# Transformer layer with gated feed-forwards, neighborhood attention and Hyena long convolution

A Trainium2 kernel in raw Bass, and a series of changes to it. Each change is traced through the code, then its result is given.

Weight tiles stream into a ring of four slots; the scalar engine writes each unit's high half to `ring_hi`, the pool engine writes the low half to `ring_lo`, and the tensor engine forms each product of a ring tile with three matmuls in `mm3`. The layer runs a gated feed-forward block, then a mixer that combines windowed attention with a Fourier-domain long convolution, then a second feed-forward block, each followed by `layer_norm`. The eight PSUM banks `ps[0]` to `ps[7]` are reused from stage to stage, with `ps[6]` and `ps[7]` also named `MEAN` and `VAR`. Each engine has its own instruction stream, and counting semaphores order every handover of a slot, buffer or bank. Some counters, such as `m_made`, are preset to 2, so that the first two turns of a two-set loop need no earlier reader.

## The inputs

The reference program's inputs, by name, type and shape:

~~~text
x: float32 [1, 512, 1024]
ln1_g: float32 [1, 1024]
ln1_b: float32 [1, 1024]
ffn1_w1: float32 [1, 1024, 2816]
ffn1_w3: float32 [1, 1024, 2816]
ffn1_w2: float32 [1, 2816, 1024]
w_in: float32 [1, 1024, 5120]
b_gate: float32 [1, 2048]
na_rpb: float32 [1, 8, 15, 31]
hy_short_w: float32 [1, 3, 1536]
hy_short_b: float32 [1, 1536]
hy_filt_w1: float32 [1, 33, 64]
hy_filt_b1: float32 [1, 64]
hy_filt_w2: float32 [1, 64, 64]
hy_filt_b2: float32 [1, 64]
hy_filt_w3: float32 [1, 64, 2048]
hy_filt_b3: float32 [1, 2048]
hy_filt_freq: float32 [1, 64]
hy_bias: float32 [1, 2, 512]
w_pa: float32 [1, 512, 1024]
w_pb: float32 [1, 512, 1024]
w_out: float32 [1, 1024, 1024]
ln2_g: float32 [1, 1024]
ln2_b: float32 [1, 1024]
ffn2_w1: float32 [1, 1024, 2816]
ffn2_w3: float32 [1, 1024, 2816]
ffn2_w2: float32 [1, 2816, 1024]
ln3_g: float32 [1, 1024]
ln3_b: float32 [1, 1024]
~~~

## The kernel

This version passes the check below. Parts that the changes do not touch are left out, as marked.

~~~python
from contextlib import ExitStack
import numpy as np
import concourse.bass as bass
from concourse import mybir
F32 = mybir.dt.float32
F32R = mybir.dt.float32r
ALU = mybir.AluOpType
ACT = mybir.ActivationFunctionType
AX = mybir.AxisListType
P = 128
D_MODEL, SEQ, D_FF = 1024, 512, 2816
GRID_W, KW, KH = 64, 16, 8
ROWS = SEQ // GRID_W
HEADS, HEAD_DIM = 8, 64
HY_WIDTH, HY_ORDER, EMB, HID = 512, 2, 33, 64
DEPTH = 1
ALPHA = (2 * DEPTH) ** 0.25
LN_EPS = 1e-5
DT = D_MODEL // P
FT = D_FF // P
CT = HY_WIDTH // P
TT = SEQ // P
HALF = SEQ // 2
UP_W = DT * P
DOWN_K = FT // 2
DOWN_W = DOWN_K * P
SLOTS = 4
UP_UNITS, DOWN_UNITS = 2 * FT, 2 * DT
FFN_UNITS = UP_UNITS + DOWN_UNITS
FFN_SLOTS = UP_UNITS + 2 * DOWN_UNITS
U_HYENA, U_Q, U_K, U_V, U_MIX, U_OUT = 0, 3 * CT, 4 * CT, 5 * CT, 6 * CT, 6 * CT + 3 * DT
MIX_UNITS = U_OUT + DT
RESIDUAL_TILES = DT
C_LN = 0
C_GATE = C_LN + 6 * DT
C_SW = C_GATE + 2 * DT
C_SB = C_SW + 9 * CT
C_HB = C_SB + 3 * CT
N_PARAM = C_HB + HY_ORDER * CT
SEG = (KH - 1) * (2 * KW - 1) + 2 * KW
BLOCKS = GRID_W // KW
KEYS = 2 * P
MASKED = -1e30
MAGIC = 1.5 * 2 ** 23
TWO_PI_PARTS = (6.28125, 0.0019350051879882812, 3.019916050561733e-07)
class Steps:
    def __init__(self, eng, sem):
        self.eng, self.sem, self.n, self.turn, self.first = eng, sem, 0, None, 0
    def then(self, ins):
        ins.then_inc(self.sem, 1)
        self.n += 1
        self.eng.wait_ge(self.sem, self.n if self.turn is None else self.turn + self.n)
    def loop(self, i, per_turn):
        self.turn, self.first, self.per_turn = i * per_turn, self.n, per_turn
    def end(self, turns):
        assert self.n - self.first == self.per_turn, (self.n - self.first, self.per_turn)
        self.n = self.first + turns * self.per_turn
        self.turn = None
def build(nc, xT, params, up1, down1, mix_units, up2, down2, ident, dft, feat, filt1, filt2, filt_cols,
          filt3, decay, rpb_seg, na_mask, out):
    with ExitStack() as ctx:
        base = (nc.sbuf_base + 63) // 64 * 64
        KB = 1024
        def at(name, shape, dt, offset):
            return nc.alloc_sbuf_tensor_at(name, shape, dt, offset=base + offset)
        def sem(name):
            return ctx.enter_context(nc.semaphore(name))
# ... lines 68 to 82 left out
        R = fixed + 3712 + 576
# ... lines 84 to 140 left out
        ps = [ctx.enter_context(nc.psum_tensor(f"ps{n}", [P, SEQ], F32)) for n in range(8)]
        MEAN, VAR = ps[6], ps[7]
# ... lines 143 to 157 left out
        dve_step, pool_step, act_step = sem("dve_step"), sem("pool_step"), sem("act_step")
        hid_mm, arg_ready, hid_ready, ones_row = sem("hid_mm"), sem("arg_ready"), sem("hid_ready"), sem("ones_row")
        dft_hi_ready, dft_ready = sem("dft_hi_ready"), sem("dft_ready")
        proj_freed, pad_ready, conv_ready = sem("proj_freed"), sem("pad_ready"), sem("conv_ready")
        w_f3_ready, filt_mm, taps_made, taps_hi_ready, taps_ready = (
            sem("w_f3_ready"), sem("filt_mm"), sem("taps_made"), sem("taps_hi_ready"), sem("taps_ready"))
        energy_ready, energy_mm, energy_eps, energy_std, scale_ready = (
            sem("energy_ready"), sem("energy_mm"), sem("energy_eps"), sem("energy_std"), sem("scale_ready"))
        spec_mm, spec_half, spec_freed = sem("spec_mm"), sem("spec_half"), sem("spec_freed")
        zt_ready, z_hi_ready, z_ready = sem("zt_ready"), sem("z_hi_ready"), sem("z_ready")
        sin_products, spec_made, spec_hi_ready, spec_ready = (
            sem("sin_products"), sem("spec_made"), sem("spec_hi_ready"), sem("spec_ready"))
        inv_mm, inv_ready, gated = sem("inv_mm"), sem("inv_ready"), sem("gated")
        yb_hi_ready, yb_ready = sem("yb_hi_ready"), sem("yb_ready")
        qk_ready, vt_ready, v_mm, v_ready = sem("qk_ready"), sem("vt_ready"), sem("v_mm"), sem("v_ready")
        bias_ready, score_mm, scored, max_ready, exp_ready, prob_ready = (
            sem("bias_ready"), sem("score_mm"), sem("scored"), sem("max_ready"), sem("exp_ready"),
            sem("prob_ready"))
        pt_mm, pt_ready, pv_mm, ya_hi_ready, ya_ready = (
            sem("pt_mm"), sem("pt_ready"), sem("pv_mm"), sem("ya_hi_ready"), sem("ya_ready"))
        gates_ready, m_made, m_hi_ready, m_ready = (
            sem("gates_ready"), sem("m_made"), sem("m_hi_ready"), sem("m_ready"))
        SHIFT_TILES = 4
        SHIFT_AFTER = (6, 5, 6)
        UNIT0 = {"ffn1": 0, "mix": FFN_UNITS, "ffn2": FFN_UNITS + MIX_UNITS}
        SLOT0 = {"ffn1": 0, "mix": FFN_SLOTS, "ffn2": FFN_SLOTS + MIX_UNITS}
        def pad_of(n):
            return u_pad1 if n >= 8 and n % 2 == 0 else u_pad
        AHEAD = 3
        def used(phase, slots):
            return SLOTS + SLOT0[phase] + slots
        block = ctx.enter_context(nc.Block())
        @block.sync
        def _(sp):
            for q in range(4):
                sp.dma_start(y[:, 2 * q:2 * q + 2, :], xT[:, 2 * q:2 * q + 2, :]).then_inc(x_loaded[q], 16)
                if q < 2:
                    sp.dma_start(raw[:, q, 0:UP_W], up1[q]).then_inc(raw_loaded[q], 16)
# ... lines 196 to 206 left out
            def ffn(up, down, u0):
                skip = 2 if u0 == 0 else 0
                units(up[skip:], UP_W, UP_UNITS - skip, u0 + skip)
                units(down, DOWN_W, DOWN_UNITS, u0 + UP_UNITS)
# ... lines 211 to 228 left out
        def _(pool):
# ... lines 230 to 236 left out
            def square_adds(n):
                for d in range(1, DT - 1):
                    pool.wait_ge(squared, n * DT + d + 1)
                    other = squares[:, 0, :] if d == 1 else square_sum[:]
                    if d > 1:
                        pool.wait_ge(square_added, n * (DT - 2) + d - 1)
                    pool.tensor_tensor(square_sum[:], other, squares[:, d % 2, :], ALU.add
                                       ).then_inc(square_added, 1)
            def up_units(n, unit0):
                with pool.Fori(0, n // SLOTS) as i:
                    for s in range(SLOTS):
                        split(s, UP_W, s % 2, i * SLOTS + (unit0 + s))
            def down_units(unit0):
                with pool.Fori(0, DOWN_UNITS // 2) as i:
                    for s in range(2):
                        split(2 * s, DOWN_W, s, i * 2 + (unit0 + s))
# ... lines 253 to 256 left out
            mix_lo_done = [0]
            def mix_lo(n):
                while mix_lo_done[0] <= n:
                    m = mix_lo_done[0]
                    split(m % SLOTS, UP_W, m % 2, u0 + m)
                    mix_lo_done[0] += 1
            def energy_tile(n):
                t, sq = n % TT, tap_sq[n % 2]
                pool.wait_ge(taps_hi_ready, 2 * n + 2)
                if t == 0 and n:
                    pool.wait_ge(energy_mm, 1)
                for way in range(2):
                    if t == 0 and way == 0:
                        continue
                    first = sq[:, 0, :] if t == 0 else energy[:]
                    if not (n == 0 and way == 1):
                        pool.wait_ge(energy_ready, 2 * n + way - 1 - (n // TT))
                    pool.tensor_tensor(energy[:], first, sq[:, way, :], ALU.add).then_inc(energy_ready, 1)
            def sin_terms(o, kt):
                zs = spec_z[:, kt, 1]
                if kt == 0:
                    pool.wait_ge(spec_freed, 12 + 4 * o)
                if o or kt:
                    pool.wait_ge(spec_made, 2 * (2 * o + kt))
                pool.tensor_tensor(prod[1][:], zs, spec_k[o][:, kt, 1], ALU.mult).then_inc(sin_products, 1)
                pool.tensor_tensor(zs, zs, spec_k[o][:, kt, 0], ALU.mult).then_inc(sin_products, 1)
            mix_lo(3)
            pool.wait_ge(mixer_loaded, 48)
            pool.wait_ge(dft_hi_ready, 1)
            pool.tensor_tensor(dft_lo[:], dft_raw[:], dft_hi[:].bitcast(F32), ALU.subtract).then_inc(dft_ready, 1)
            for n in range(2 * TT):
                mix_lo(AHEAD + (n if n <= TT else (n + TT) // 2))
                energy_tile(n)
            mix_lo(AHEAD + TT + 2)
            for o in range(HY_ORDER):
                sin_terms(o, 0)
                mix_lo((12, 17)[o])
                sin_terms(o, 1)
                mix_lo((15, 19)[o])
            mix_lo(U_MIX + 3)
            pool.wait_ge(na_loaded, 32)
            pool.wait_ge(gated, 2 * CT)
            for h in range(HEADS):
# ... lines 300 to 310 left out
                last.then_inc(bias_ready, 1)
            up_units(MIX_UNITS - U_MIX - 4, u0 + U_MIX + 4)
            square_adds(1)
            up_units(UP_UNITS, UNIT0["ffn2"])
# ... lines 315 to 317 left out
        def _(pe):
            def mm3(out_ps, lhs_hi, lhs_lo, rhs_hi, rhs_lo, start, stop, **kw):
                pe.matmul(out_ps, lhs_hi, rhs_hi, start=start, stop=False, **kw)
                pe.matmul(out_ps, lhs_hi, rhs_lo, start=False, stop=False, **kw)
                return pe.matmul(out_ps, lhs_lo, rhs_hi, start=False, stop=stop, **kw)
            def tile_of(slot, k):
                a = slot * UP_W + k * P
                return ring_hi[:, a:a + P], ring_lo[:, a:a + P]
            def unit_times(slot, out_ps, mov_hi, mov_lo, tiles=DT, first=0, start=True, stop=True):
                for k in range(tiles):
                    w_hi, w_lo = tile_of(slot, k + first)
                    last = mm3(out_ps, w_hi, w_lo, mov_hi(k), mov_lo(k), start and k == 0,
                               stop and k == tiles - 1)
                return last
# ... lines 332 to 342 left out
            def ffn_up(f, unit0, x_count):
                def turn(i, parts_of_turn):
                    for s in parts_of_turn:
                        if s % 2 == 0:
                            pe.wait_ge(up_freed, i * 2 + (f * FT + s // 2 + 1))
                        pe.wait_ge(unit_lo, i * SLOTS + (unit0 + s + 1))
                        unit_times(s, ps[s][:], *x_tile).then_inc(ring_freed, 1)
                pe.wait_ge(up_freed, f * FT + 1)
                first_pair(unit0, x_count)
                turn(0, (2, 3))
                with pe.Fori(1, FT // 2) as i:
                    turn(i, range(SLOTS))
            def ffn_down(f, r0, unit0):
# ... lines 356 to 372 left out
                if f == 0:
                    pe.wait_ge(hid_ready, 1)
                    pe.matmul(ps[7][0:HID, :], w_f2[:], hid1[:], start=True, stop=True).then_inc(hid_mm, 1)
                out_tile(DT - 2)
                out_tile(DT - 1)
            def shift_sum(n):
                pe.wait_ge(y_summed, n + 1)
                pe.matmul(MEAN[:], mean_of[:], y_sum[:], start=True, stop=True).then_inc(shift_mm, 1)
            def layer_norm(n):
                pe.wait_ge(c_summed, n + 1)
                pe.matmul(MEAN[:], mean_of[:], y_sum[:], start=True, stop=False)
                pe.wait_ge(res_freed, 2 + (n + 1) * DT)
                pe.matmul(MEAN[:], mean_of[:], y[:, DT - 1, :], start=False, stop=True).then_inc(mean_ready, 1)
                pe.wait_ge(square_added, (n + 1) * (DT - 2))
                pe.matmul(VAR[:], mean_of[:], square_sum[:], start=True, stop=False)
                pe.wait_ge(squared, (n + 1) * DT)
                pe.matmul(VAR[:], mean_of[:], squares[:, 1, :], start=False, stop=True).then_inc(var_ready, 1)
            pe.wait_ge(mean_set, 3)
            ffn_up(0, 0, 0)
            pe.wait_ge(filt_loaded, 64)
            pe.matmul(ps[7][0:HID, :], w_f1[:], feat_sb[:], start=True, stop=True).then_inc(hid_mm, 1)
            ffn_down(0, 0, UP_UNITS)
            layer_norm(0)
            u0 = UNIT0["mix"]
            def project(n):
                pe.wait_ge(proj_freed, n + 1)
                pe.wait_ge(unit_lo, u0 + n + 1)
                unit_times(n % SLOTS, ps[n % 2][:], *x_tile).then_inc(ring_freed, 1)
            def filter_tile(n):
# ... lines 402 to 404 left out
                if n == TT:
                    pe.wait_ge(spec_freed, 4)
                tokens = hid[:, t * P:(t + 1) * P]
                for way in range(2):
                    col = (way * HY_ORDER + o) * HY_WIDTH
                    last = pe.matmul(ps[2 + 2 * (n % 2) + way][:], tokens, w_f3[:, col:col + HY_WIDTH],
                                     start=True, stop=True)
                last.then_inc(filt_mm, 1)
            def spectrum(v0, src, kinds):
# ... lines 414 to 420 left out
                                hi, lo = (w[:, 2 * rs + odd, t, kt * P:(kt + 1) * P] for w in (dft_hi, dft_lo))
                                s_hi, s_lo = src(rs, 2 * odd + t)
                                last = mm3(ps[2 + 2 * rs + odd][:], hi, lo, s_hi, s_lo, t == 0, t == 1)
                        last.then_inc(spec_mm, 1)
            taps = lambda rs, t: (taps_hi[:, rs, t, :], taps_lo[:, rs, t, :])
            z_of = lambda rs, t: (zy_hi[:, t, :], zy_lo[:, t, :])
            def energy_sum(o):
                pe.wait_ge(energy_ready, (2 * TT - 1) * (o + 1))
                for c in range(CT):
                    last = pe.matmul(ps[7][:, o * CT + c:o * CT + c + 1], energy[:, c * P:(c + 1) * P], mean_of[:, 0:1],
                                     start=True, stop=True)
                last.then_inc(energy_mm, 1)
            def turn_z(o):
                for t in range(TT):
                    if t >= 2:
                        pe.wait_ge(z_ready, o * TT + t - 1)
                    if o == 0 and t == 1:
                        pe.wait_ge(energy_eps, 1)
                    for c in range(CT):
                        last = pe.transpose(ps[6 + t % 2][:, c * P:(c + 1) * P],
                                            parts[o][:, c, t * P:(t + 1) * P], eye[:])
                    last.then_inc(zt_ready, 1)
            def inverse(o, kt):
                for rs in range(2):
                    pe.wait_ge(spec_ready, 4 * o + 2 * kt + rs + 1)
                    for c in range(CT):
                        cols = slice(c * P, (c + 1) * P)
                        for odd, mat in ((0, 4 + rs), (1, 1 + 2 * rs)):
                            a = 2 * rs + odd
                            first = kt == 0 and odd == 0 and rs == 0
                            last = mm3(ps[2 + c][:, odd * HALF:(odd + 1) * HALF],
                                       zy_hi[:, a, cols], zy_lo[:, a, cols],
                                       dft_hi[:, mat, kt, :], dft_lo[:, mat, kt, :],
                                       first, kt == 1 and rs == 1, skip_group_check=True)
                        if kt == 1 and rs == 1:
                            last.then_inc(inv_ready, 1)
                    if kt == 0:
# ... lines 458 to 460 left out
            pe.wait_ge(ones_row, 1)
            pe.wait_ge(hid_ready, 2)
            pe.wait_ge(w_f3_ready, 1)
            filter_tile(0)
# ... lines 465 to 469 left out
            pe.wait_ge(dft_ready, 1)
            pe.wait_ge(taps_ready, TT)
            spectrum(0, taps, 2)
            energy_sum(0)
# ... lines 474 to 479 left out
            pe.wait_ge(conv_ready, CT)
            pe.wait_ge(taps_ready, 2 * TT)
            spectrum(4, taps, 2)
            energy_sum(1)
            FILL = (((7, 8, 9), (10,), (11,)), ((12, 13, 14), (15,), (16, 17, 18, 19)))
# ... lines 485 to 508 left out
            def score(h):
                if h >= 2:
                    pe.wait_ge(scored, 2 * (h - 1))
                row = slice((h % 2) * HEAD_DIM, (h % 2 + 1) * HEAD_DIM)
                for b in range(BLOCKS):
                    q = qT[row, h // 2, b * P:(b + 1) * P]
                    bank, col = ps[2 * (h % 2) + b // 2], (b % 2) * KEYS
                    if b < 3:
                        last = pe.matmul(bank[:, col:col + KEYS], q, kT[row, h // 2, b * P:(b + 2) * P],
                                         start=True, stop=True)
                    else:
                        pe.matmul(bank[:, col:col + P], q, kT[row, h // 2, 3 * P:4 * P], start=True, stop=True)
                        last = pe.matmul(bank[:, col + P:col + KEYS], q, kT[row, h // 2, 0:P],
                                         start=True, stop=True)
                    if b % 2:
                        last.then_inc(score_mm, 1)
# ... lines 525 to 533 left out
            def values(h):
                if h % 2 == 0 and h >= 4:
                    pe.wait_ge(ya_ready, h // 2 - 1)
                for b in range(BLOCKS):
                    if b % 2 == 0:
                        pe.wait_ge(pt_ready, 2 * h + b // 2 + 1)
                    out_ps = ps[6 + (h // 2) % 2][(h % 2) * HEAD_DIM:(h % 2 + 1) * HEAD_DIM, b * P:(b + 1) * P]
                    for n in range(2):
                        col = (b % 2) * KEYS + n * P
                        last = pe.matmul(out_ps, v_sb[:, (b + n) % 4, h * HEAD_DIM:(h + 1) * HEAD_DIM],
                                         probsT[:, b // 2, col:col + P], start=n == 0, stop=n == 1)
                    if b % 2:
                        last.then_inc(pv_mm, 1)
            pe.wait_ge(v_ready, 4)
            pe.wait_ge(qk_ready, 2 * CT)
            score(0)
            score(1)
            for h in range(HEADS):
                turn_probs(h)
                if h + 2 < HEADS:
                    score(h + 2)
                values(h)
            ya_t = (lambda k: ya_hi[:, k, :], lambda k: ya_lo[:, k, :])
            yb_t = (lambda k: yb_hi[:, k, :], lambda k: yb_lo[:, k, :])
            with pe.Fori(0, 2) as i:
                for d in range(4):
                    b0 = 4 - 4 * (d % 2)
                    pe.wait_ge(m_made, i * 4 + (d + 1))
                    for m in range(3):
                        n = 3 * d + m
                        pe.wait_ge(unit_lo, i * 12 + (u0 + U_MIX + n + 1))
                        if m < 2:
                            last = unit_times(n % SLOTS, ps[b0 + m][:], *x_tile)
                        else:
                            pe.wait_ge(ya_ready, CT)
                            pe.wait_ge(yb_ready, CT)
                            unit_times(n % SLOTS, ps[b0 + 2][:], *ya_t, tiles=CT)
                            last = unit_times(n % SLOTS, ps[b0 + 3][:], *yb_t, tiles=CT, first=CT)
                        last.then_inc(ring_freed, 1)
            for d in range(DT):
                if d == 0:
                    pe.wait_ge(m_made, 2 + DT - 1)
                pe.wait_ge(res_freed, RESIDUAL_TILES + d + 1)
                pe.wait_ge(unit_lo, u0 + U_OUT + d + 1)
                for k in range(DT):
                    if d == 0:
                        pe.wait_ge(m_ready, k + 1)
                    w_hi, w_lo = tile_of(d % SLOTS, k)
                    last = mm3(ps[4 + d % 2][:], w_hi, w_lo, m_hi[:, k, :], m_lo[:, k, :], k == 0, k == DT - 1)
                last.then_inc(ring_freed, 1)
                if d == SHIFT_AFTER[1] - 1:
                    shift_sum(1)
            layer_norm(1)
# ... lines 587 to 590 left out
        def _(act):
# ... lines 592 to 596 left out
            def unit_hi_of(width, slot, raw_slot, nth_load, slots_taken):
                act.wait_ge(raw_loaded[raw_slot], nth_load * 16)
                act.wait_ge(ring_freed, slots_taken)
                act.activation(ring_hi[:, slot * UP_W:slot * UP_W + width], raw[:, raw_slot, 0:width],
                               ACT.Copy).then_inc(unit_hi, 1)
            def up_hi(phase, n, i=0):
                unit_hi_of(UP_W, n % SLOTS, n % 2, i * 2 + (UNIT0[phase] // 2 + n // 2 + 1),
                           i * 4 + (SLOT0[phase] + n + 1))
            def down_hi(phase, n, i=0):
                unit_hi_of(DOWN_W, 2 * (n % 2), n % 2, i + ((UNIT0[phase] + UP_UNITS) // 2 + n // 2 + 1),
                           i * 4 + (SLOT0[phase] + UP_UNITS + 2 * (n + 1)))
            mix_hi_done = [0]
            def mix_hi(n):
                while mix_hi_done[0] <= min(n, MIX_UNITS - 1):
                    up_hi("mix", mix_hi_done[0])
                    mix_hi_done[0] += 1
            def ffn_up(f):
                phase = ("ffn1", "ffn2")[f]
                def tile(j, p, i):
                    act.wait_ge(ring_freed, i * 4 + used(phase, 2 * j + 2))
                    act.activation(act_gate[p], ps[2 * p][:], ACT.Silu).then_inc(gate_ready, 1)
                    act.wait_ge(up_freed, i * 2 + (2 + f * FT + j + 1))
                    act.activation(h_hi[:, i * 2 + j, :], h_prod[p], ACT.Copy).then_inc(h_hi_ready, 1)
                with act.Fori(0, FT // 2 - 1) as i:
                    for p in range(2):
                        up_hi(phase, 2 * p + AHEAD, i)
                        up_hi(phase, 2 * p + AHEAD + 1, i)
                        tile(p, p, i)
                up_hi(phase, UP_UNITS - 1)
                tile(FT - 2, 0, 0)
                down_hi(phase, 0)
                tile(FT - 1, 1, 0)
                down_hi(phase, 1)
                if f == 0:
                    act.wait_ge(arg_ready, 1)
                    act.activation(hid1[:], arg[:], ACT.Sin).then_inc(hid_ready, 1)
                with act.Fori(0, DOWN_UNITS // 2 - 1) as i:
                    for s in range(2):
                        down_hi(phase, 2 + s, i)
                if f == 0:
                    act.wait_ge(arg_ready, 2)
                    act.activation(hid[0:HID, :], arg[:], ACT.Sin).then_inc(hid_ready, 1)
            def layer_norm(n, last):
                for d in range(DT):
                    if d < SHIFT_AFTER[n]:
                        act.wait_ge(shifted, sum(SHIFT_AFTER[:n]) + d + 1)
                    else:
                        act.wait_ge(res_freed, 2 + n * DT + d + 1)
                    if d >= 2:
                        act.wait_ge(square_added, n * (DT - 2) + max(d - 2, 1))
                    act.activation(squares[:, d % 2, :], y[:, d, :], ACT.Square).then_inc(squared, 1)
                    if d == DT - 2:
                        act.activation(one[:], mean_of[:, 0:1], ACT.Sqrt)
                        if n == 0:
                            mix_hi(1)
                        if n == 1:
                            up_hi("ffn2", 0)
                            up_hi("ffn2", 1)
                act.wait_ge(mean_ready, n + 1)
                act.activation(offset_sq[:], MEAN[:], ACT.Square).then_inc(offset_ready, 1)
                act.wait_ge(var_eps, n + 1)
                act.activation(rstd[:], rstd[:], ACT.Sqrt).then_inc(std_ready, 1)
                if n == 0:
                    mix_hi(3)
                if n == 1:
                    up_hi("ffn2", 2)
                for d in range(DT):
                    b = par[:, (2 * n + 1) * DT + d:(2 * n + 1) * DT + d + 1]
                    act.wait_ge(scaled, n * DT + d + 1)
                    if last:
                        act.activation(y[:, d, :], y[:, d, :], ACT.Identity, bias=b).then_inc(final_ready, 1)
                    else:
                        act.activation(x_hi[:, d, :], y[:, d, :], ACT.Identity, bias=b).then_inc(x_hi_ready, 1)
            split_x((0,))
# ... lines 671 to 702 left out
            def tap_hi(n):
# ... lines 704 to 706 left out
                if n >= 2:
                    act.wait_ge(energy_ready, 2 * (n - 1) - 1 - (n - 2) // TT)
                act.activation(taps_hi[:, :, n % TT, :], tap_pm[n % 2][:], ACT.Copy).then_inc(taps_hi_ready, 1)
                act.activation(tap_sq[n % 2][:], tap_pm[n % 2][:], ACT.Square).then_inc(taps_hi_ready, 1)
            def spec_evac(v0):
                for v in range(v0, v0 + 4):
                    act.wait_ge(spec_mm, v + 1)
                    if v >= 1:
                        act.wait_ge(spec_freed, v)
                    act.activation(half_spec[:], ps[2 + 2 * (v % 2)][:], ACT.Copy).then_inc(spec_half, 1)
# ... lines 717 to 747 left out
            for o in range(HY_ORDER):
# ... lines 749 to 751 left out
                if o == 0:
                    act.wait_ge(energy_eps, 1)
                    act.activation(kernel_scale[:], kernel_scale[:], ACT.Sqrt).then_inc(energy_std, 1)
                spec_evac(8 + 4 * o)
# ... lines 756 to 767 left out
            for n in range(CT):
# ... lines 769 to 773 left out
                act.sem_inc(proj_freed, 1)
            mix_hi(U_MIX + 3)
            for g in range(TT):
                act.wait_ge(v_mm, g + 1)
# ... lines 778 to 794 left out
                    exp_scores(h + 2)
                if h % 2:
                    c = h // 2
                    act.wait_ge(pv_mm, 2 * (h + 1))
                    act.activation(by_block(ya_hi, c), ps[6 + c % 2][:].rearrange(
                        "p (b r w) -> p b r w", b=BLOCKS, w=KW), ACT.Copy).then_inc(ya_hi_ready, 1)
            for d in range(DT):
                mix_hi(U_MIX + 3 * d + 2 + AHEAD)
                act.wait_ge(ring_freed, used("mix", U_MIX + 3 * (d + 1)))
                b0 = 4 - 4 * (d % 2)
                for br, dst in ((0, gate_a), (1, gate_b)):
                    col = C_GATE + br * DT + d
                    last = act.activation(dst[:, d % 2, :], ps[b0 + br][:], ACT.Sigmoid, bias=par[:, col:col + 1])
                last.then_inc(gates_ready, 1)
                act.wait_ge(m_made, 2 + d + 1)
                act.activation(m_hi[:, d, :], gate_a[:, d % 2, :], ACT.Copy).then_inc(m_hi_ready, 1)
            mix_hi(MIX_UNITS - 1)
            layer_norm(1, False)
            ffn_up(1)
            layer_norm(2, True)
        @block.vector
        def _(dve):
            step = Steps(dve, dve_step)
            dve.memset(mean_of[:], 1.0 / D_MODEL).then_inc(mean_set, 1)
            dve.memset(hid[HID:HID + 1, :], 1.0).then_inc(ones_row, 1)
            dve.memset(u_pad[:, 0:1], 0.0).then_inc(mean_set, 1)
            dve.memset(u_pad[:, SEQ + 1:SEQ + 2], 0.0).then_inc(mean_set, 1)
            dve.sem_inc(up_freed, 2)
            dve.sem_inc(res_freed, 2)
            dve.sem_inc(m_made, 2)
            dve.sem_inc(proj_freed, 2)
            def ffn_up(f):
                with dve.Fori(0, FT // 2) as i:
                    for p in range(2):
                        dve.wait_ge(gate_ready, i * 2 + (f * FT + p + 1))
                        dve.tensor_tensor(h_prod[p], act_gate[p], ps[2 * p + 1][:], ALU.mult
                                          ).then_inc(up_freed, 1)
                        dve.wait_ge(h_hi_ready, i * 2 + (f * FT + p + 1))
                        dve.tensor_tensor(h_lo[:, i * 2 + p, :], h_prod[p], h_hi[:, i * 2 + p, :].bitcast(F32),
                                          ALU.subtract).then_inc(h_ready, 1)
            def residual(r0, scale, phase, slot0, slots):
                n = r0 // RESIDUAL_TILES
                S = SHIFT_AFTER[n]
                for d in range(DT):
# ... lines 839 to 855 left out
                    if d == S - 1:
# ... lines 857 to 861 left out
                        for e in range(S):
                            dve.tensor_tensor(y[:, e, :], y[:, e, :], shift[:], ALU.subtract).then_inc(shifted, 1)
                        dve.wait_ge(shifted, sum(SHIFT_AFTER[:n + 1]))
                        for e in range(S, DT):
                            last = dve.scalar_tensor_tensor(y[:, e, :], x_lo[:, e, :].bitcast(F32), scale,
# ... lines 867 to 881 left out
            def layer_norm(n, eps, last):
                def centre(d):
                    step.then(dve.tensor_tensor(y[:, d, :], y[:, d, :], MEAN[:], ALU.subtract))
                dve.wait_ge(squared, (n + 1) * DT)
                dve.wait_ge(offset_ready, n + 1)
                for d in range(2):
                    centre(d)
                dve.wait_ge(var_ready, n + 1)
                dve.scalar_tensor_tensor(rstd[:], VAR[:], eps, offset_sq[:], ALU.add, ALU.subtract
                                         ).then_inc(var_eps, 1)
                for d in range(2, 4):
                    centre(d)
                dve.wait_ge(std_ready, n + 1)
                step.then(dve.reciprocal(rstd[:], rstd[:]))
                def low(d):
                    dve.wait_ge(x_hi_ready, (n + 1) * DT + d + 1)
                    b = par[:, (2 * n + 1) * DT + d:(2 * n + 1) * DT + d + 1]
                    dve.scalar_tensor_tensor(x_lo[:, d, :], y[:, d, :], b, x_hi[:, d, :].bitcast(F32),
                                             ALU.add, ALU.subtract).then_inc(x_ready, 1)
                for d in range(DT):
                    g = par[:, 2 * n * DT + d:2 * n * DT + d + 1]
                    dve.scalar_tensor_tensor(y[:, d, :], y[:, d, :], g, rstd[:], ALU.mult, ALU.mult
                                             ).then_inc(scaled, 1)
                    if d + 4 < DT:
                        centre(d + 4)
                    if d >= 1 and not last:
                        low(d - 1)
                if not last:
                    low(DT - 1)
            def sin_argument(n):
# ... lines 912 to 919 left out
                pi = 3.1415925
                dve.tensor_scalar(arg[:], arg[:], pi, -pi, ALU.min, ALU.max).then_inc(arg_ready, 1)
            for d in range(DT):
                dve.wait_ge(x_hi_ready, d + 1)
# ... lines 924 to 927 left out
            residual(0, 2 * ALPHA, "ffn1", UP_UNITS, 4)
            layer_norm(0, 4 * LN_EPS, False)
            def short_conv(n):
                part, c = n // CT, n % CT
                dst = parts[part][:, c, :].rearrange("p (two s) -> p s two", two=2)
                dve.wait_ge(pad_ready, 2 * n + 2)
                for tap in (0, 2):
                    col = C_SW + tap * 3 * CT + n
                    src = pad_of(n)[:, tap:tap + SEQ].rearrange("p (s two) -> p s two", two=2)
                    last = dve.scalar_tensor_tensor(dst, src, par[:, col:col + 1], dst, ALU.mult, ALU.add)
                    if tap == 0:
                        step.then(last)
                last.then_inc(conv_ready, 1)
            def sum_filters():
                dve.wait_ge(mixer_loaded, 48)
                w = HY_ORDER * HY_WIDTH
                step.then(dve.tensor_tensor(w_f3[:, 0:w], w_f3[:, 0:w], w_f3[:, w:], ALU.add))
                dve.scalar_tensor_tensor(w_f3[:, w:], w_f3[:, w:], -2.0, w_f3[:, 0:w], ALU.mult, ALU.add
                                         ).then_inc(w_f3_ready, 1)
            def tap_tile(n):
                t, pm = n % TT, tap_pm[n % 2]
                dve.wait_ge(filt_mm, n + 1)
                b0 = 2 + 2 * (n % 2)
                if n >= 2:
                    dve.wait_ge(taps_ready, n - 1)
                    dve.wait_ge(taps_hi_ready, 2 * (n - 1))
                dve.tensor_tensor(pm[:, 0, :], decay_sb[:, t, :], ps[b0][:], ALU.mult)
                last = dve.tensor_tensor(pm[:, 1, :], decay_sb[:, t, :], ps[b0 + 1][:], ALU.mult)
                if t == 0:
                    step.then(last)
                    step.then(dve.tensor_tensor(pm[0:1, 0, :], pm[0:1, 0, :], pm[0:1, 1, :], ALU.add))
                    step.then(dve.tensor_scalar(pm[0:1, 1, :], pm[0:1, 0, :], 0.5, None, ALU.mult))
                    last = dve.tensor_scalar(pm[0:1, 0, :], pm[0:1, 0, :], 0.5, None, ALU.mult)
                last.then_inc(taps_made, 1)
            def tap_low(n):
                dve.wait_ge(taps_hi_ready, 2 * n + 1)
                dve.tensor_tensor(taps_lo[:, :, n % TT, :], tap_pm[n % 2][:],
                                  taps_hi[:, :, n % TT, :].bitcast(F32), ALU.subtract).then_inc(taps_ready, 1)
            def kernel_energy():
                dve.wait_ge(energy_mm, 2)
                dve.tensor_scalar(kernel_scale[:].rearrange("p o c -> p (o c)"), ps[7][:, 0:HY_ORDER * CT],
                                  float(D_MODEL / 2 * SEQ ** 2), 1e-12 * SEQ ** 2, ALU.mult, ALU.add
                                  ).then_inc(energy_eps, 1)
            def spec_evac(v0, dst):
                for v in range(v0, v0 + 4):
                    kt, rs = (v - v0) // 2, v % 2
                    dve.wait_ge(spec_half, v + 1)
                    odd = ps[3 + 2 * rs][:]
                    dve.tensor_tensor(dst[:, kt, rs, 0, :], half_spec[:], odd, ALU.add)
                    if rs == 0:
                        last = dve.tensor_tensor(dst[:, kt, rs, 1, :], half_spec[:], odd, ALU.subtract)
                    else:
                        last = dve.tensor_tensor(dst[:, kt, rs, 1, :], odd, half_spec[:], ALU.subtract)
                    last.then_inc(spec_freed, 1)
# ... lines 982 to 1003 left out
            def gate(o, c):
# ... lines 1005 to 1010 left out
                if o == 0:
                    dve.tensor_tensor(z1[:, c, :], z, z1[:, c, :], ALU.mult).then_inc(gated, 1)
                else:
                    last = dve.tensor_tensor(z0[:, c, :].rearrange("p (s two) -> p two s", two=2),
                                             z.rearrange("p (two s) -> p two s", two=2),
# ... lines 1016 to 1025 left out
            spec_evac(0, spec_k[0])
            for n in (TT, TT + 1, TT + 2, TT + 3):
                if n == TT + 2:
                    short_conv(TT + 1)
                tap_tile(n)
                if n > TT:
                    tap_low(n - 1)
            tap_low(2 * TT - 1)
            short_conv(TT + 2)
            dve.wait_ge(energy_ready, HY_ORDER * (2 * TT - 1))
            spec_evac(4, spec_k[1])
            kernel_energy()
            for o in range(HY_ORDER):
                for t in range(TT):
                    dve.wait_ge(z_hi_ready, o * TT + t + 1)
                    dve.tensor_tensor(zy_lo[:, t, :], ps[6 + t % 2][:], zy_hi[:, t, :].bitcast(F32),
                                      ALU.subtract).then_inc(z_ready, 1)
                if o == 0:
                    dve.wait_ge(energy_std, 1)
# ... lines 1045 to 1060 left out
            for c in range(CT):
                dve.wait_ge(yb_hi_ready, c + 1)
                dve.tensor_tensor(yb_lo[:, c, :], z0[:, c, :], yb_hi[:, c, :].bitcast(F32), ALU.subtract
                                  ).then_inc(yb_ready, 1)
            by_block = lambda t, c: t[:, c, :].rearrange("p (r b w) -> p b r w", b=BLOCKS, w=KW)
            def softmax_front(h):
                dve.wait_ge(bias_ready, h + 1)
                if h >= 3:
                    dve.wait_ge(pt_mm, 2 * (h - 2))
                for j in range(2):
                    dve.wait_ge(score_mm, 2 * h + j + 1)
                    dve.scalar_tensor_tensor(probs[:, h % 3, 2 * j:2 * j + 2, :].rearrange("p a k -> p (a k)"),
                                             ps[2 * (h % 2) + j][:], HEAD_DIM ** -0.5,
                                             bias_sb[:, h % 2, j:j + 2, :].rearrange("p a k -> p (a k)"),
                                             ALU.mult, ALU.add).then_inc(scored, 1)
                dve.wait_ge(scored, 2 * h + 2)
                dve.tensor_reduce(neg_max[:, h, :], probs[:, h % 3], AX.X, ALU.max, negate=True
                                  ).then_inc(max_ready, 1)
            def softmax_back(h):
# ... lines 1080 to 1086 left out
            def ya_low(c):
                dve.wait_ge(ya_hi_ready, c + 1)
                dve.tensor_tensor(by_block(ya_lo, c), ps[6 + c % 2][:].rearrange(
                    "p (b r w) -> p b r w", b=BLOCKS, w=KW), by_block(ya_hi, c).bitcast(F32),
                    ALU.subtract).then_inc(ya_ready, 1)
            softmax_front(0)
            softmax_front(1)
            for h in range(HEADS):
                softmax_back(h)
                if h % 2 == 0 and h >= 2:
                    ya_low(h // 2 - 1)
                if h + 2 < HEADS:
                    softmax_front(h + 2)
            ya_low(CT - 1)
            for d in range(DT):
                s, b0 = d % 2, 4 - 4 * (d % 2)
                dve.wait_ge(gates_ready, d + 1)
                dve.tensor_tensor(gate_a[:, s, :], gate_a[:, s, :], ps[b0 + 2][:], ALU.mult)
                step.then(dve.tensor_tensor(gate_b[:, s, :], gate_b[:, s, :], ps[b0 + 3][:], ALU.mult))
                dve.tensor_tensor(gate_a[:, s, :], gate_a[:, s, :], gate_b[:, s, :], ALU.add).then_inc(m_made, 1)
                dve.wait_ge(m_hi_ready, d + 1)
                dve.tensor_tensor(m_lo[:, d, :], gate_a[:, s, :], m_hi[:, d, :].bitcast(F32), ALU.subtract
                                  ).then_inc(m_ready, 1)
            residual(RESIDUAL_TILES, ALPHA, "mix", U_OUT, 1)
            layer_norm(1, LN_EPS, False)
            ffn_up(1)
            residual(2 * RESIDUAL_TILES, 2 * ALPHA, "ffn2", UP_UNITS, 4)
            layer_norm(2, 4 * LN_EPS, True)
def _dft_tables():
    k = np.arange(HALF)[None, :]
    s = np.arange(HALF)[:, None]
    def angle(t):
        return np.pi * (((2 * k + 1) * t) % (4 * SEQ)) / (2 * SEQ)
# ... lines 1120 to 1123 left out
def _split_tokens():
    return np.concatenate([np.arange(0, SEQ, 2), np.arange(1, SEQ, 2)])
# ... lines 1126 to 1153 left out
def _col_tiles(w, first, n):
    kt = w.shape[0] // P
    t = w[:, first:first + n * P].reshape(kt, P, n, P)
    return np.ascontiguousarray(t.transpose(2, 1, 0, 3)).reshape(n, P, kt * P)
def _up_units(w1, w3):
    return np.ascontiguousarray(np.stack([_col_tiles(w1, 0, FT), _col_tiles(w3, 0, FT)], axis=1)
                                ).reshape(UP_UNITS, P, UP_W)
def _down_units(w2):
    t = w2.reshape(2, DOWN_K, P, DT, P).transpose(3, 0, 2, 1, 4)
    return np.ascontiguousarray(t).reshape(DOWN_UNITS, P, DOWN_W)
# ... lines 1164 to 1180 left out
def _columns(v):
    return np.asarray(v).reshape(-1, P).T
def kernel(**inputs):
# ... lines 1184 to 1209 left out
    args = [nc.dram_tensor(n, v.shape, mybir.dt.from_np(v.dtype), kind="ExternalInput").ap()
            for n, v in arrays.items()]
    args.append(nc.dram_tensor("out_yT", (P, DT, SEQ), F32, kind="ExternalOutput").ap())
# ... lines 1213 to 1216 left out
~~~

## The check

Each version is built for the chip and then run in the instruction-level simulator with its race detector on. The run must end, and the outputs must be finite and agree with the reference within bounds. A version can fail by a data race (a PSUM bank conflict among them), a semaphore race, a deadlock, NaN or inf, wrong values, a read of memory that it has not written, or a refusal by the build. The simulator fills memory that was never written with NaN and refuses most reads of bytes that still belong to an earlier tile.

## Change 1, to the kernel above

~~~diff
--- before.py
+++ after.py
@@ -183,7 +183,6 @@
         SLOT0 = {"ffn1": 0, "mix": FFN_SLOTS, "ffn2": FFN_SLOTS + MIX_UNITS}
         def pad_of(n):
             return u_pad1 if n >= 8 and n % 2 == 0 else u_pad
-        AHEAD = 3
         def used(phase, slots):
             return SLOTS + SLOT0[phase] + slots
         block = ctx.enter_context(nc.Block())
@@ -285,9 +284,9 @@
             pool.wait_ge(dft_hi_ready, 1)
             pool.tensor_tensor(dft_lo[:], dft_raw[:], dft_hi[:].bitcast(F32), ALU.subtract).then_inc(dft_ready, 1)
             for n in range(2 * TT):
-                mix_lo(AHEAD + (n if n <= TT else (n + TT) // 2))
+                mix_lo(4 + min(n, 6))
                 energy_tile(n)
-            mix_lo(AHEAD + TT + 2)
+            mix_lo(10)
             for o in range(HY_ORDER):
                 sin_terms(o, 0)
                 mix_lo((12, 17)[o])
@@ -553,11 +552,13 @@
                 if h + 2 < HEADS:
                     score(h + 2)
                 values(h)
+            pe.wait_ge(ya_ready, CT)
+            pe.wait_ge(yb_ready, CT)
             ya_t = (lambda k: ya_hi[:, k, :], lambda k: ya_lo[:, k, :])
             yb_t = (lambda k: yb_hi[:, k, :], lambda k: yb_lo[:, k, :])
             with pe.Fori(0, 2) as i:
                 for d in range(4):
-                    b0 = 4 - 4 * (d % 2)
+                    b0 = 4 * (d % 2)
                     pe.wait_ge(m_made, i * 4 + (d + 1))
                     for m in range(3):
                         n = 3 * d + m
@@ -605,6 +606,7 @@
             def down_hi(phase, n, i=0):
                 unit_hi_of(DOWN_W, 2 * (n % 2), n % 2, i + ((UNIT0[phase] + UP_UNITS) // 2 + n // 2 + 1),
                            i * 4 + (SLOT0[phase] + UP_UNITS + 2 * (n + 1)))
+            AHEAD = 3
             mix_hi_done = [0]
             def mix_hi(n):
                 while mix_hi_done[0] <= min(n, MIX_UNITS - 1):
@@ -641,6 +643,8 @@
                     if d < SHIFT_AFTER[n]:
                         act.wait_ge(shifted, sum(SHIFT_AFTER[:n]) + d + 1)
                     else:
+                        if n == 1:
+                            mix_hi(MIX_UNITS - 1)
                         act.wait_ge(res_freed, 2 + n * DT + d + 1)
                     if d >= 2:
                         act.wait_ge(square_added, n * (DT - 2) + max(d - 2, 1))
@@ -801,14 +805,14 @@
             for d in range(DT):
                 mix_hi(U_MIX + 3 * d + 2 + AHEAD)
                 act.wait_ge(ring_freed, used("mix", U_MIX + 3 * (d + 1)))
-                b0 = 4 - 4 * (d % 2)
+                b0 = 4 * (d % 2)
                 for br, dst in ((0, gate_a), (1, gate_b)):
                     col = C_GATE + br * DT + d
                     last = act.activation(dst[:, d % 2, :], ps[b0 + br][:], ACT.Sigmoid, bias=par[:, col:col + 1])
                 last.then_inc(gates_ready, 1)
                 act.wait_ge(m_made, 2 + d + 1)
                 act.activation(m_hi[:, d, :], gate_a[:, d % 2, :], ACT.Copy).then_inc(m_hi_ready, 1)
-            mix_hi(MIX_UNITS - 1)
+            mix_hi(MIX_UNITS - 2)
             layer_norm(1, False)
             ffn_up(1)
             layer_norm(2, True)
@@ -949,7 +953,6 @@
                 dve.wait_ge(filt_mm, n + 1)
                 b0 = 2 + 2 * (n % 2)
                 if n >= 2:
-                    dve.wait_ge(taps_ready, n - 1)
                     dve.wait_ge(taps_hi_ready, 2 * (n - 1))
                 dve.tensor_tensor(pm[:, 0, :], decay_sb[:, t, :], ps[b0][:], ALU.mult)
                 last = dve.tensor_tensor(pm[:, 1, :], decay_sb[:, t, :], ps[b0 + 1][:], ALU.mult)
@@ -1032,7 +1035,6 @@
                     tap_low(n - 1)
             tap_low(2 * TT - 1)
             short_conv(TT + 2)
-            dve.wait_ge(energy_ready, HY_ORDER * (2 * TT - 1))
             spec_evac(4, spec_k[1])
             kernel_energy()
             for o in range(HY_ORDER):
@@ -1099,7 +1101,7 @@
                     softmax_front(h + 2)
             ya_low(CT - 1)
             for d in range(DT):
-                s, b0 = d % 2, 4 - 4 * (d % 2)
+                s, b0 = d % 2, 4 * (d % 2)
                 dve.wait_ge(gates_ready, d + 1)
                 dve.tensor_tensor(gate_a[:, s, :], gate_a[:, s, :], ps[b0 + 2][:], ALU.mult)
                 step.then(dve.tensor_tensor(gate_b[:, s, :], gate_b[:, s, :], ps[b0 + 3][:], ALU.mult))
~~~

The change swaps the mixing banks in all three engines, moves the last mixing unit's `mix_hi` into `layer_norm(1)`, hoists copies of the `ya_ready` and `yb_ready` waits, re-paces `mix_lo`, and drops two vector waits. Two things are to be checked: whether `layer_norm(1)` reaches that `mix_hi` without a wait depending on it, and whether the output projection writes `ps[4]` only after its last mixing readers.

For d below 5, `layer_norm(1)` skips the new call, so five squares precede unit 55's conversion. The square for d = 2 waits for `square_added` at 6 + 1 = 7. The pool engine reaches `square_adds(1)` only after `up_units(MIX_UNITS - U_MIX - 4, u0 + U_MIX + 4)`, which ends with unit 55. The tensor engine reads `ring_hi` behind `unit_lo` alone, so a low half follows its high half, and the waits form a circle.

At d = 7, `b0` is now 4, so a sigmoid reads `ps[4]`. The projection's first write there waits for `m_made` at 9, supplied by d = 6, and for unit 48, converted before that sigmoid. It is unordered.

An earlier stage breaks first. `tap_low(5)` reads `tap_pm[1]` and brings `taps_ready` to 6. `tap_tile(7)` comes next and overwrites `tap_pm[1]`; the dropped wait asked for n - 1 = 6. The remaining `taps_hi_ready` at 12 covers only the scalar engine's reads. The Trainium skill's page "VectorE: DVE Perf Modes" says the gap between vector instructions is no data fence. The two race.

Verdict: it fails with a data race.

Result: the version failed with a data race.

~~~text
RaceCondition: Single-core race (core 0)
WRITE(tap_pm1_93) without proper synchronization with prior op READ(tap_pm1_93) which is DVE instruction #178, but this WRITE is only synchronized with DVE instructions through #174.
Prior Instruction I-4994 : DVE TensorTensor wait:S[taps_hi_ready]>=11 out=[dt.float32r@taps_lo_87_set+512:[[4096, 128], [2048, 2], [1, 512]]] in=[dt.float32@tap_pm1_93_set:[[1024, 128], [1, 1024]], dt.float32@taps_hi_86_set+512:[[4096, 128], [2048, 2], [1, 512]]] op=AluOpType.subtract  update:S[taps_ready]++1
Current Instruction I-4997 : DVE TensorTensor wait:S[taps_hi_ready]>=12 out=[dt.float32@tap_pm1_93_set:[[1024, 128], [1, 512]]] in=[dt.float32@decay_sb_85_set+1536:[[2048, 128], [1, 512]], dt.float32@ps4_set:[[512, 128], [1, 512]]] op=AluOpType.mult 
~~~

## Change 2, to the kernel above

~~~diff
--- before.py
+++ after.py
@@ -381,10 +381,10 @@
             def layer_norm(n):
                 pe.wait_ge(c_summed, n + 1)
                 pe.matmul(MEAN[:], mean_of[:], y_sum[:], start=True, stop=False)
+                pe.wait_ge(square_added, (n + 1) * (DT - 2))
+                pe.matmul(VAR[:], mean_of[:], square_sum[:], start=True, stop=False)
                 pe.wait_ge(res_freed, 2 + (n + 1) * DT)
                 pe.matmul(MEAN[:], mean_of[:], y[:, DT - 1, :], start=False, stop=True).then_inc(mean_ready, 1)
-                pe.wait_ge(square_added, (n + 1) * (DT - 2))
-                pe.matmul(VAR[:], mean_of[:], square_sum[:], start=True, stop=False)
                 pe.wait_ge(squared, (n + 1) * DT)
                 pe.matmul(VAR[:], mean_of[:], squares[:, 1, :], start=False, stop=True).then_inc(var_ready, 1)
             pe.wait_ge(mean_set, 3)
@@ -633,9 +633,6 @@
                 with act.Fori(0, DOWN_UNITS // 2 - 1) as i:
                     for s in range(2):
                         down_hi(phase, 2 + s, i)
-                if f == 0:
-                    act.wait_ge(arg_ready, 2)
-                    act.activation(hid[0:HID, :], arg[:], ACT.Sin).then_inc(hid_ready, 1)
             def layer_norm(n, last):
                 for d in range(DT):
                     if d < SHIFT_AFTER[n]:
@@ -645,6 +642,9 @@
                     if d >= 2:
                         act.wait_ge(square_added, n * (DT - 2) + max(d - 2, 1))
                     act.activation(squares[:, d % 2, :], y[:, d, :], ACT.Square).then_inc(squared, 1)
+                    if n == 0 and d == SHIFT_AFTER[n] - 1:
+                        act.wait_ge(arg_ready, 2)
+                        act.activation(hid[0:HID, :], arg[:], ACT.Sin).then_inc(hid_ready, 1)
                     if d == DT - 2:
                         act.activation(one[:], mean_of[:, 0:1], ACT.Sqrt)
                         if n == 0:
~~~

The change issues the first `VAR` matmul before the last `MEAN` matmul in the tensor engine's `layer_norm`, and moves the second `Sin` activation into the scalar engine's `layer_norm(0)`. Two things are to be checked: whether `ps[7]` has been read by `sin_argument` before `VAR` is written there, and whether the second `arg_ready` increment can arrive without depending on anything the scalar engine issues after that wait.

`MEAN` is `ps[6]` and `VAR` is `ps[7]`, so the two open accumulation groups lie in different banks. The first `VAR` matmul waits for `square_added` at 6. The pool engine's addition for d = 6 waits for `squared` at 7, and the scalar engine issues that seventh square after the moved `act.wait_ge(arg_ready, 2)`, placed at d = 5. `arg_ready` is raised by the closing clamp of `sin_argument`, so its reads of `ps[7]` are over before `VAR` is written.

The second sine's input comes from the tensor engine's second `hid_mm` matmul, issued before `layer_norm(0)` behind `hid_ready` at 1, the first sine. In the kernel above the scalar engine stops at the `arg_ready` wait before any square, so the second increment needs no square. The six squares now ahead of it use `shifted` up to 6 and `square_added` up to 3. The printed wait for the second sine, `pe.wait_ge(hid_ready, 2)`, follows `layer_norm(0)`. The scalar engine waits for `mean_ready` only after all eight squares, so the tensor engine's new order closes no circle.

Verdict: it passes the check.

Result: the version passed the check.

## Change 3, to the kernel above

~~~diff
--- before.py
+++ after.py
@@ -427,15 +427,13 @@
             def energy_sum(o):
                 pe.wait_ge(energy_ready, (2 * TT - 1) * (o + 1))
                 for c in range(CT):
-                    last = pe.matmul(ps[7][:, o * CT + c:o * CT + c + 1], energy[:, c * P:(c + 1) * P], mean_of[:, 0:1],
+                    last = pe.matmul(ps[7][:, c:c + 1], energy[:, c * P:(c + 1) * P], mean_of[:, 0:1],
                                      start=True, stop=True)
                 last.then_inc(energy_mm, 1)
             def turn_z(o):
                 for t in range(TT):
                     if t >= 2:
                         pe.wait_ge(z_ready, o * TT + t - 1)
-                    if o == 0 and t == 1:
-                        pe.wait_ge(energy_eps, 1)
                     for c in range(CT):
                         last = pe.transpose(ps[6 + t % 2][:, c * P:(c + 1) * P],
                                             parts[o][:, c, t * P:(t + 1) * P], eye[:])
@@ -553,11 +551,13 @@
                 if h + 2 < HEADS:
                     score(h + 2)
                 values(h)
+            pe.wait_ge(ya_ready, CT)
+            pe.wait_ge(yb_ready, CT)
             ya_t = (lambda k: ya_hi[:, k, :], lambda k: ya_lo[:, k, :])
             yb_t = (lambda k: yb_hi[:, k, :], lambda k: yb_lo[:, k, :])
             with pe.Fori(0, 2) as i:
                 for d in range(4):
-                    b0 = 4 - 4 * (d % 2)
+                    b0 = 4 * (d % 2)
                     pe.wait_ge(m_made, i * 4 + (d + 1))
                     for m in range(3):
                         n = 3 * d + m
~~~

The change makes `energy_sum` write the same `ps[7]` columns for both orders, drops the `energy_eps` wait from `turn_z`, adds `ya_ready` and `yb_ready` waits before the mixing loop, and changes `b0` there on the tensor engine. Two things are to be checked: whether `ps[7]` holds both orders' energies when `kernel_energy` reads it, and whether all three engines use the same banks for each `d`.

`energy_sum(0)` and `energy_sum(1)` now both write columns 0 to 3 of `ps[7]`, while `kernel_energy` reads `ps[7][:, 0:HY_ORDER * CT]`, eight columns. Columns 0 to 3 end with the second order's energies in place of the first's, and columns 4 to 7 hold no energy, so both halves of `kernel_scale` would be wrong.

In the mixing loop the tensor engine takes `b0` = 0 for d = 0, while the scalar and vector engines still compute 4. The banks disagree there too, but that loop comes much later.

The conflict met first is on the read in `kernel_energy` itself. That read waits for `energy_mm` at 2, the end of `energy_sum(1)`. The removed wait in `turn_z` needed `energy_eps`, which `kernel_energy` raises, so the transposes for t = 1 stand after `energy_sum(1)`. They write `ps[6 + t % 2]`, which is `ps[7]`, and the `z_ready` wait begins only at t = 2. Now the tensor engine can write bank 7 while the vector engine reads it. The Trainium skill's page "PSUM — Partial Sum Buffer" says that such accesses collide without arbitration, so this is a data race.

Verdict: it fails with a data race.

Result: the version failed with a data race.

~~~text
PsumBankConflict: PSUM bank conflict (core 0): DVE READ(ps7) and the earlier PE WRITE(ps7) both use PSUM bank 7, partitions 0-31, and nothing orders them: the earlier instruction is PE instruction #1887 and engine DVE is only synchronized with PE instructions through #1879. Two engines may not access one 2048-byte PSUM bank within the same 32-partition quadrant at the same time, reads included and whether or not their bytes overlap (here partitions 0-127 on PE and 0-127 on DVE): the bank is one single-ported RAM per partition and the hardware does not arbitrate. On trn2 the NEFF runs to completion and NRT reports TRAINIUM_NC_ERROR_TYPE_PSUM_COLLISION (NRT_EXEC_COMPLETED_WITH_ERR, code 1004), a colliding read can return corrupted data and a colliding Activation or DVE write is mostly dropped; measured for every pairing of a PE write, an Activation read or write and a DVE read or write in one block, clean across quadrants and across banks. Order the two with a semaphore wait, or put them on different banks. (neuron-cc's scheduler fences such pairs, in a pass concourse does not run; Tile serializes the accesses to each PSUM bank.)
[cut]
~~~

## Change 4, to the kernel above

~~~diff
--- before.py
+++ after.py
@@ -571,8 +571,6 @@
                             last = unit_times(n % SLOTS, ps[b0 + 3][:], *yb_t, tiles=CT, first=CT)
                         last.then_inc(ring_freed, 1)
             for d in range(DT):
-                if d == 0:
-                    pe.wait_ge(m_made, 2 + DT - 1)
                 pe.wait_ge(res_freed, RESIDUAL_TILES + d + 1)
                 pe.wait_ge(unit_lo, u0 + U_OUT + d + 1)
                 for k in range(DT):
@@ -605,6 +603,7 @@
             def down_hi(phase, n, i=0):
                 unit_hi_of(DOWN_W, 2 * (n % 2), n % 2, i + ((UNIT0[phase] + UP_UNITS) // 2 + n // 2 + 1),
                            i * 4 + (SLOT0[phase] + UP_UNITS + 2 * (n + 1)))
+            AHEAD = 3
             mix_hi_done = [0]
             def mix_hi(n):
                 while mix_hi_done[0] <= min(n, MIX_UNITS - 1):
@@ -641,6 +640,8 @@
                     if d < SHIFT_AFTER[n]:
                         act.wait_ge(shifted, sum(SHIFT_AFTER[:n]) + d + 1)
                     else:
+                        if n == 1:
+                            mix_hi(MIX_UNITS - 1)
                         act.wait_ge(res_freed, 2 + n * DT + d + 1)
                     if d >= 2:
                         act.wait_ge(square_added, n * (DT - 2) + max(d - 2, 1))
~~~

The change removes the `m_made` wait before the output projection, defines `AHEAD` again inside the scalar engine's block, and adds a `mix_hi(MIX_UNITS - 1)` call inside `layer_norm` for `n == 1`. Two things are to be checked: whether the projection's first write to `ps[4]` still follows every read of the mixing results there, and whether `mix_hi` still converts each unit once and in ring order.

With `b0 = 4 - 4 * (d % 2)`, d = 6 is the last turn to use `ps[4]` to `ps[7]`; d = 7 uses `ps[0]` to `ps[3]`. The projection's first matmul waits for `unit_lo` at u0 + 49, which is unit 48. At d = 6 the scalar engine's call reaches unit 47; unit 48 is converted by the call for d = 7, `mix_hi(50)`. Before that call stands `act.wait_ge(m_made, 2 + d + 1)` for d = 6, a count of 9. The vector engine raises that count after `gates_ready` at 7 and after its reads of `ps[6]` and `ps[7]`. The tensor engine reads `ring_hi` behind `unit_lo` alone, so `unit_lo` at u0 + 49 stands behind the conversion. The write to `ps[4]` therefore still follows every reader of d = 6, the same 9 that the removed line asked for.

`mix_hi_done` is one shared counter. The call `mix_hi(MIX_UNITS - 1)` ahead of `layer_norm(1, False)` leaves it at 56, so the new calls at d = 5, 6 and 7 find 56 above 55 and emit nothing. The inner `AHEAD = 3` repeats the outer value ahead of its uses.

Verdict: it passes the check.

Result: the version passed the check.

## Change 5, to the kernel above

~~~diff
--- before.py
+++ after.py
@@ -808,7 +808,7 @@
                 last.then_inc(gates_ready, 1)
                 act.wait_ge(m_made, 2 + d + 1)
                 act.activation(m_hi[:, d, :], gate_a[:, d % 2, :], ACT.Copy).then_inc(m_hi_ready, 1)
-            mix_hi(MIX_UNITS - 1)
+            mix_hi(MIX_UNITS - 2)
             layer_norm(1, False)
             ffn_up(1)
             layer_norm(2, True)
@@ -1099,7 +1099,7 @@
                     softmax_front(h + 2)
             ya_low(CT - 1)
             for d in range(DT):
-                s, b0 = d % 2, 4 - 4 * (d % 2)
+                s, b0 = d % 2, 4 * (d % 2)
                 dve.wait_ge(gates_ready, d + 1)
                 dve.tensor_tensor(gate_a[:, s, :], gate_a[:, s, :], ps[b0 + 2][:], ALU.mult)
                 step.then(dve.tensor_tensor(gate_b[:, s, :], gate_b[:, s, :], ps[b0 + 3][:], ALU.mult))
~~~

The change stops the scalar engine's `mix_hi` one unit earlier before `layer_norm(1)`, and changes `b0` in the vector engine's mixing loop. Two things are to be checked: whether every mixing unit is still converted to `ring_hi` and counted in `unit_hi` before the `ffn2` units, and whether the vector engine reads `ps[b0 + 2]` and `ps[b0 + 3]` from the banks the tensor engine wrote for that `d`.

The scalar engine's mixing loop ends with `mix_hi(50)`, and the call after it now stops at unit 54. The conversions that follow are `up_hi("ffn2", ...)`, so unit 55 never gets its high half. The pool engine splits unit 55 ahead of `square_adds(1)`, and the scalar engine's square for d = 2 in `layer_norm(1)` waits for `square_added` at 7. That would stop the kernel, but only after the mixing loop.

For d = 0 the tensor and scalar engines take `b0` = 4, so the branch products go to `ps[6]` and `ps[7]`. The vector engine now takes `b0` = 0 and reads `ps[2]` and `ps[3]` behind `gates_ready` at 1. For d = 1 the tensor engine has `b0` = 0 and writes `ps[2]`. Its `m_made` wait there is for 2, already met by `dve.sem_inc(m_made, 2)`, its `unit_lo` wait is for unit 29, converted by `mix_hi(29)` ahead of the sigmoids for d = 0, and `ya_ready` and `yb_ready` are raised before the vector engine's mixing loop. Nothing places that write after the read for d = 0. The two engines meet unordered in bank 2 across all partitions, a data race.

Verdict: it fails with a data race.

Result: the version failed with a data race.

~~~text
PsumBankConflict: PSUM bank conflict (core 0): PE WRITE(ps2) and the earlier DVE READ(ps2) both use PSUM bank 2, partitions 0-31, and nothing orders them: the earlier instruction is DVE instruction #367 and engine PE is only synchronized with DVE instructions through #366. Two engines may not access one 2048-byte PSUM bank within the same 32-partition quadrant at the same time, reads included and whether or not their bytes overlap (here partitions 0-127 on DVE and 0-127 on PE): the bank is one single-ported RAM per partition and the hardware does not arbitrate. On trn2 the NEFF runs to completion and NRT reports TRAINIUM_NC_ERROR_TYPE_PSUM_COLLISION (NRT_EXEC_COMPLETED_WITH_ERR, code 1004), a colliding read can return corrupted data and a colliding Activation or DVE write is mostly dropped; measured for every pairing of a PE write, an Activation read or write and a DVE read or write in one block, clean across quadrants and across banks. Order the two with a semaphore wait, or put them on different banks. (neuron-cc's scheduler fences such pairs, in a pass concourse does not run; Tile serializes the accesses to each PSUM bank.)
[cut]
~~~

## Change 6, on top of change 4

~~~diff
--- before.py
+++ after.py
@@ -553,11 +553,13 @@
                 if h + 2 < HEADS:
                     score(h + 2)
                 values(h)
+            pe.wait_ge(ya_ready, CT)
+            pe.wait_ge(yb_ready, CT)
             ya_t = (lambda k: ya_hi[:, k, :], lambda k: ya_lo[:, k, :])
             yb_t = (lambda k: yb_hi[:, k, :], lambda k: yb_lo[:, k, :])
             with pe.Fori(0, 2) as i:
                 for d in range(4):
-                    b0 = 4 - 4 * (d % 2)
+                    b0 = 4 * (d % 2)
                     pe.wait_ge(m_made, i * 4 + (d + 1))
                     for m in range(3):
                         n = 3 * d + m
@@ -565,8 +567,6 @@
                         if m < 2:
                             last = unit_times(n % SLOTS, ps[b0 + m][:], *x_tile)
                         else:
-                            pe.wait_ge(ya_ready, CT)
-                            pe.wait_ge(yb_ready, CT)
                             unit_times(n % SLOTS, ps[b0 + 2][:], *ya_t, tiles=CT)
                             last = unit_times(n % SLOTS, ps[b0 + 3][:], *yb_t, tiles=CT, first=CT)
                         last.then_inc(ring_freed, 1)
@@ -603,7 +603,6 @@
             def down_hi(phase, n, i=0):
                 unit_hi_of(DOWN_W, 2 * (n % 2), n % 2, i + ((UNIT0[phase] + UP_UNITS) // 2 + n // 2 + 1),
                            i * 4 + (SLOT0[phase] + UP_UNITS + 2 * (n + 1)))
-            AHEAD = 3
             mix_hi_done = [0]
             def mix_hi(n):
                 while mix_hi_done[0] <= min(n, MIX_UNITS - 1):
@@ -802,7 +801,7 @@
             for d in range(DT):
                 mix_hi(U_MIX + 3 * d + 2 + AHEAD)
                 act.wait_ge(ring_freed, used("mix", U_MIX + 3 * (d + 1)))
-                b0 = 4 - 4 * (d % 2)
+                b0 = 4 * (d % 2)
                 for br, dst in ((0, gate_a), (1, gate_b)):
                     col = C_GATE + br * DT + d
                     last = act.activation(dst[:, d % 2, :], ps[b0 + br][:], ACT.Sigmoid, bias=par[:, col:col + 1])
~~~

The change moves the `ya_ready` and `yb_ready` waits ahead of the tensor engine's mixing loop, changes `b0` in the tensor and scalar engines, and removes the scalar block's own `AHEAD`. Two things are to be checked: whether all three engines use the same banks for each `d`, and whether the output projection writes `ps[4]` and `ps[5]` only after the last reads of the mixing results there.

For d = 0 the tensor and scalar engines now take `b0` = 0: the branch products go to `ps[2]` and `ps[3]`, and the sigmoids read `ps[0]` and `ps[1]`. The vector engine still computes `4 - 4 * (d % 2)` = 4 and reads `ps[6]` and `ps[7]` behind `gates_ready` at 1. For d = 1 the tensor engine has `b0` = 4 and writes its third unit's products into `ps[6]` and `ps[7]`. Its `m_made` wait there is for 2, the preset value, and its `unit_lo` wait is for unit 29, converted by `mix_hi(29)` ahead of the sigmoids for d = 0, so neither covers the vector engine's read for d = 0. Write and read meet unordered in bank 6, a data race.

At d = 7 the sigmoids read `ps[4]` and `ps[5]`. The projection's first write to `ps[4]` waits for unit 48, converted by `mix_hi(50)` ahead of those sigmoids, and for `m_ready` at 1. So `ps[4]` is unordered too. `ps[5]` is written after `m_ready` at 8, which stands behind `gates_ready` at 8, so it is safe. The conflict on `ps[6]` is met first, six turns earlier.

Verdict: it fails with a data race.

Result: the version failed with a data race.

~~~text
PsumBankConflict: PSUM bank conflict (core 0): PE WRITE(ps6) and the earlier DVE READ(ps6) both use PSUM bank 6, partitions 0-31, and nothing orders them: the earlier instruction is DVE instruction #367 and engine PE is only synchronized with DVE instructions through #366. Two engines may not access one 2048-byte PSUM bank within the same 32-partition quadrant at the same time, reads included and whether or not their bytes overlap (here partitions 0-127 on DVE and 0-127 on PE): the bank is one single-ported RAM per partition and the hardware does not arbitrate. On trn2 the NEFF runs to completion and NRT reports TRAINIUM_NC_ERROR_TYPE_PSUM_COLLISION (NRT_EXEC_COMPLETED_WITH_ERR, code 1004), a colliding read can return corrupted data and a colliding Activation or DVE write is mostly dropped; measured for every pairing of a PE write, an Activation read or write and a DVE read or write in one block, clean across quadrants and across banks. Order the two with a semaphore wait, or put them on different banks. (neuron-cc's scheduler fences such pairs, in a pass concourse does not run; Tile serializes the accesses to each PSUM bank.)
[cut]
~~~
